# A change to a kernel

A Trainium2 kernel in Tile for eight cores. Each change is traced through the code before it is run; then its result is given, and at the end why.

## The inputs

From the reference program:

~~~python
D_MODEL = 1024
BATCH = 1
SEQ = 2048
DEPTH = 1
HEAD_DIM = 64
ATTN_WIDTH = 3 * D_MODEL // 4
N_ATTN_HEADS = ATTN_WIDTH // HEAD_DIM
CONV_WIDTH = D_MODEL - ATTN_WIDTH
MIX_WIDTH = ATTN_WIDTH + CONV_WIDTH
IN_WIDTH = 4 * ATTN_WIDTH + 4 * CONV_WIDTH
CONV_K = 3
DILATED_PATTERNS = ((128, 1), (512, 4), (2048, 16))
BLOCK = 128
ROPE_THETA = 10000.0
NORM_EPS = 1e-6
kernel_name = "hybrid_dilated_attn_shortconv_layer"
_drawn_inputs = setup_float32
def setup_float32(seed: int = 0) -> dict:
    key = jax.random.key(0)
    ks = jax.random.split(key, 6)
    x = jax.random.normal(ks[0], (BATCH, SEQ, D_MODEL), jnp.float32)
    norm_pre_g = 1.0 + 0.01 * jax.random.normal(ks[1], (D_MODEL,), jnp.float32)
    w_in = jax.random.normal(ks[2], (D_MODEL, IN_WIDTH), jnp.float32) * D_MODEL ** -0.5
    conv_w = jax.random.normal(ks[3], (CONV_K, CONV_WIDTH), jnp.float32) * CONV_K ** -0.5
    w_out = jax.random.normal(ks[4], (MIX_WIDTH, D_MODEL), jnp.float32) * MIX_WIDTH ** -0.5
    norm_post_g = 1.0 + 0.01 * jax.random.normal(ks[5], (D_MODEL,), jnp.float32)
    return {"x": x, "norm_pre_g": norm_pre_g, "w_in": w_in, "conv_w": conv_w,
            "w_out": w_out, "norm_post_g": norm_post_g}
def setup_float32(seed=0):
    import zlib
    import numpy as np
    out = dict(_drawn_inputs(seed))
    spreads = {}
    factors = {'norm_pre_g': 3.561, 'norm_post_g': 7.66}
    for name, (base, spread) in spreads.items():
        noise = np.random.default_rng([zlib.crc32(name.encode()), seed]).standard_normal(out[name].shape)
        drawn = base * np.exp(spread * noise) if base else spread * noise
        out[name] = __import__('jax').numpy.asarray(drawn.astype(out[name].dtype))
    for name, factor in factors.items():
        out[name] = (out[name] * factor).astype(out[name].dtype)
    return out
def setup_inputs():
    return {k: jnp.asarray(v).astype(jnp.bfloat16) for k, v in setup_float32(0).items()}
~~~

## The kernel

This version passes the check below. Parts that the changes do not touch are left out, as marked.

~~~python
import numpy as np
import ml_dtypes
from concourse import mybir
import concourse.bass as bass
BF = mybir.dt.bfloat16
F32 = mybir.dt.float32
ACTF = mybir.ActivationFunctionType
ALU = mybir.AluOpType
NPBF = ml_dtypes.bfloat16
SHIFT = 24.0
LO, HI = float(NPBF(np.exp(-70.0))), float(NPBF(np.exp(70.0)))
def input_shard_spec():
    return {}
def _consts():
    pos = np.arange(2048, dtype=np.float64)
    inv = 10000.0 ** (-np.arange(32, dtype=np.float64) * 2.0 / 64)
    ang = inv[:, None] * pos[None, :]
    cos = np.tile(np.cos(ang), (4, 1))
    s = np.sin(ang)
    sin = np.concatenate([-s, s, -s, s], 0)
    cs = np.stack([cos, sin], 1).astype(NPBF)
    perm = np.zeros((128, 128))
# ... lines 23 to 25 left out
    sq = np.stack([ident, perm], 1).astype(NPBF)
    k = np.arange(128)[:, None]
    def masks(q1, q4):
        on = (q4[None] - k) % 4 == 0
        return [k <= q1[None], (k <= q4[None]) * (1 + on), k >= q1[None], (k >= q4[None]) * 1 + on, on]
    tabs = []
    for par in range(2):
        a, i = np.divmod(np.arange(64), 32)
        R, c = np.divmod(np.arange(64), 8)
        tabs.append(np.concatenate(masks(64 * a + 32 * par + i, 16 * R + 8 * par + c)
                                   + masks(np.arange(128), np.arange(128)), 1))
    maskb = np.stack(tabs, 0).astype(NPBF)
# ... lines 38 to 49 left out
def _exact_consts():
    ang = np.arange(2048, dtype=np.float64)[:, None] * (10000.0 ** (-np.arange(32, dtype=np.float64) * 2.0 / 64))[None]
    c, s = np.cos(ang), np.sin(ang)
    rp = np.concatenate([c, c, -s, s], 1).astype(np.float32)
    qi = np.arange(128)[:, None]
    kj = np.arange(256)[None]
    ok = (qi + 128 - kj >= 0) & (qi + 128 - kj <= 128)
    mk = np.stack([ok, ok & (kj >= 128)], 0)
    return rp, np.where(mk, 0.0, -1e30).astype(np.float32), np.eye(128).astype(NPBF)
def exact_path(tc, ins, out):
# ... lines 60 to 62 left out
    qkv = nc.dram_tensor("e_qkv", [2048, 2304], BF)
    gz = nc.dram_tensor("e_gz", [2048, 1280], F32)
    uz = nc.dram_tensor("e_uz", [2050, 256], F32)
    num = nc.dram_tensor("e_num", [3, 2048, 768], F32)
    md = nc.dram_tensor("e_md", [3, 2048, 24], F32)
    with tc.sbuf_pool(name="ec", bufs=1) as ec:
        idn = ec.tile([128, 128], BF, name="e_idn")
        nc.sync.dma_start(out=idn[:], in_=id_d[:, :])
        g8 = ec.tile([128, 1024], BF, name="e_g")
        nc.sync.dma_start(out=g8[:], in_=ins["norm_pre_g"].rearrange("(o d) -> o d", o=1).broadcast_to([128, 1024]))
        gp = ec.tile([128, 1024], BF, name="e_gp")
        nc.sync.dma_start(out=gp[:], in_=ins["norm_post_g"].rearrange("(o d) -> o d", o=1).broadcast_to([128, 1024]))
        cw = ec.tile([128, 3, 256], BF, name="e_cw")
        for j in range(3):
            nc.sync.dma_start(out=cw[:, j, :], in_=ins["conv_w"][j:j + 1, :].broadcast_to([128, 256]))
        mh = ec.tile([128, 1], F32, name="e_mh")
        nc.vector.memset(mh[:], -0.5)
        zr = ec.tile([2, 256], F32, name="e_zr")
        nc.vector.memset(zr[:], 0.0)
        nc.sync.dma_start(out=uz[0:2, :], in_=zr[:])
        def rms(wkp, xt):
            sq = wkp.tile([128, 1024], F32, name="e_sq")
            ss = wkp.tile([128, 1], F32, name="e_ss")
            nc.scalar.activation(sq[:], xt, ACTF.Square, accum_out=ss[:])
            nc.vector.tensor_scalar(ss[:], ss[:], 1.0 / 1024, 1e-6, op0=ALU.mult, op1=ALU.add)
            nc.gpsimd.tensor_tensor(ss[:], ss[:], mh[:], op=ALU.pow)
            return ss
        def silu(wkp, z, n, name):
            th = wkp.tile([128, n], F32, name=name)
            nc.scalar.activation(th[:], z, ACTF.Tanh, scale=0.5)
            nc.vector.tensor_scalar(th[:], th[:], 0.5, 0.5, op0=ALU.mult, op1=ALU.add)
            nc.vector.tensor_tensor(th[:], th[:], z, op=ALU.mult)
            return th
        with tc.sbuf_pool(name="e1", bufs=1) as e1, tc.psum_pool(name="ep1", bufs=2) as ep:
            wi = e1.tile([128, 8, 4096], BF, name="e_wi")
            nc.sync.dma_start(out=wi[:], in_=ins["w_in"].rearrange("(k p) e -> p k e", p=128))
            with tc.For_i(0, 16, 1) as i:
                r0 = i * 128
                xt = e1.tile([128, 1024], BF, name="e_x")
                nc.sync.dma_start(out=xt[:], in_=x[bass.ds(r0, 128), :])
                rp = e1.tile([128, 4, 32], F32, name="e_rp")
                nc.sync.dma_start(out=rp[:], in_=rp_d[bass.ds(r0, 128), :].rearrange("p (a f) -> p a f", a=4))
                rs = rms(e1, xt[:])
                h = e1.tile([128, 1024], BF, name="e_h")
                nc.vector.scalar_tensor_tensor(h[:], xt[:], rs[:], g8[:], op0=ALU.mult, op1=ALU.mult)
                hT = e1.tile([128, 8, 128], BF, name="e_hT")
                for k in range(8):
                    tp = ep.tile([128, 128], BF, name="e_tp")
                    nc.tensor.transpose(tp[:], h[:, 128 * k:128 * k + 128], idn[:])
                    nc.vector.tensor_copy(hT[:, k, :], tp[:])
                z = e1.tile([128, 4096], F32, name="e_z")
                for e in range(8):
                    ps = ep.tile([128, 512], F32, name="e_ps")
# ... lines 116 to 118 left out
                ro = e1.tile([128, 2304], BF, name="e_ro")
                zv = z[:, 0:1536].rearrange("p (h a f) -> p h a f", a=2, f=32)
                t1 = e1.tile([128, 24, 2, 32], F32, name="e_t1")
                t2 = e1.tile([128, 24, 2, 32], F32, name="e_t2")
# ... lines 123 to 128 left out
                go = e1.tile([128, 1280], F32, name="e_go")
# ... lines 130 to 133 left out
                u = e1.tile([128, 256], F32, name="e_u")
                nc.vector.tensor_tensor(u[:], z[:, 3072:3328], z[:, 3584:3840], op=ALU.mult)
                nc.sync.dma_start(out=uz[bass.ds(r0 + 2, 128), :], in_=u[:])
        for pi, d in enumerate((1, 4, 16)):
            with tc.sbuf_pool(name=f"e2_{d}", bufs=1) as e2, tc.psum_pool(name=f"ep2_{d}", bufs=2) as ep:
                nb = 16 // d
                with tc.For_i(0, 16, 1) as u:
                    res = u // nb
                    blk = u % nb
                    fst = (nb - blk) // nb
                    def rows(t, s, c0, c1):
                        return t[bass.ds(s, 128, d), c0:c1]
                    mk = e2.tile([128, 256], F32, name="e_mk")
# ... lines 147 to 149 left out
                    qc = e2.tile([128, 2304], BF, name="e_qc")
                    nc.sync.dma_start(out=qc[:], in_=rows(qkv, cur, 0, 2304))
                    kp = e2.tile([128, 1536], BF, name="e_kp")
                    nc.sync.dma_start(out=kp[:], in_=rows(qkv, prv, 768, 2304))
                    nm = e2.tile([128, 768], F32, name="e_nm")
                    mo = e2.tile([128, 24], F32, name="e_mo")
                    for h2 in range(6):
                        tp = ep.tile([128, 3, 128], BF, name="e_tq")
                        for j, src in enumerate((qc[:, 128 * h2:128 * h2 + 128], kp[:, 128 * h2:128 * h2 + 128], qc[:, 768 + 128 * h2:896 + 128 * h2])):
                            nc.tensor.transpose(tp[:, j, :], src, idn[:])
                        qk = e2.tile([128, 3, 128], BF, name="e_qk")
                        nc.vector.tensor_copy(qk[:], tp[:])
                        for hh in range(2):
                            hd = 2 * h2 + hh
                            pr = slice(64 * hh, 64 * hh + 64)
                            sp_ = ep.tile([128, 256], F32, name="e_sp")
                            nc.tensor.matmul(sp_[:], qk[pr, 0, :], qk[pr, 1:3, :].rearrange("p a k -> p (a k)"), start=True, stop=True)
                            s = e2.tile([128, 256], F32, name="e_s")
                            nc.vector.scalar_tensor_tensor(s[:], sp_[:], 0.125, mk[:], op0=ALU.mult, op1=ALU.add)
                            nc.vector.reduce_max(mo[:, hd:hd + 1], s[:], axis=mybir.AxisListType.X)
                            ng = e2.tile([128, 1], F32, name="e_ng")
                            nc.vector.tensor_scalar(ng[:], mo[:, hd:hd + 1], -1.0, None, op0=ALU.mult)
                            p = e2.tile([128, 256], BF, name="e_p")
                            nc.scalar.activation(p[:], s[:], ACTF.Exp, bias=ng[:], accum_out=mo[:, 12 + hd:13 + hd])
                            pt = ep.tile([128, 2, 128], BF, name="e_pt")
                            for j in range(2):
                                nc.tensor.transpose(pt[:, j, :], p[:, 128 * j:128 * j + 128], idn[:])
                            pT = e2.tile([128, 2, 128], BF, name="e_pT")
                            nc.vector.tensor_copy(pT[:], pt[:])
                            op_ = ep.tile([128, 64], F32, name="e_op")
# ... lines 180 to 184 left out
        with tc.sbuf_pool(name="e3", bufs=1) as e3, tc.psum_pool(name="ep3", bufs=2) as ep:
            wo = e3.tile([128, 8, 1024], BF, name="e_wo")
            nc.sync.dma_start(out=wo[:], in_=ins["w_out"].rearrange("(k p) d -> p k d", p=128))
            with tc.For_i(0, 16, 1) as i:
                r0 = i * 128
                nm = e3.tile([128, 3, 768], F32, name="e_nm3")
                mo = e3.tile([128, 3, 24], F32, name="e_mo3")
# ... lines 192 to 194 left out
                go = e3.tile([128, 1280], F32, name="e_go3")
                nc.sync.dma_start(out=go[:], in_=gz[bass.ds(r0, 128), :])
                us = e3.tile([128, 3, 256], F32, name="e_us")
                for j in range(3):
                    nc.sync.dma_start(out=us[:, j, :], in_=uz[bass.ds(r0 + j, 128), :])
                xt = e3.tile([128, 1024], BF, name="e_x3")
                nc.sync.dma_start(out=xt[:], in_=x[bass.ds(r0, 128), :])
                mx = e3.tile([128, 12], F32, name="e_mx")
                nc.vector.tensor_tensor(mx[:], mo[:, 0, 0:12], mo[:, 1, 0:12], op=ALU.max)
                nc.vector.tensor_tensor(mx[:], mx[:], mo[:, 2, 0:12], op=ALU.max)
                w = e3.tile([128, 3, 12], F32, name="e_w")
                D = e3.tile([128, 12], F32, name="e_D")
                t = e3.tile([128, 12], F32, name="e_t")
# ... lines 208 to 216 left out
                o = e3.tile([128, 12, 64], F32, name="e_o")
# ... lines 218 to 225 left out
                mix = e3.tile([128, 1024], BF, name="e_mix")
# ... lines 227 to 232 left out
                mT = e3.tile([128, 8, 128], BF, name="e_mT")
                for k in range(8):
                    tp = ep.tile([128, 128], BF, name="e_tp3")
                    nc.tensor.transpose(tp[:], mix[:, 128 * k:128 * k + 128], idn[:])
                    nc.vector.tensor_copy(mT[:, k, :], tp[:])
                y = e3.tile([128, 1024], F32, name="e_y")
                for hf in range(2):
                    ps = ep.tile([128, 512], F32, name="e_ps3")
# ... lines 241 to 245 left out
                ot = e3.tile([128, 1024], BF, name="e_ot")
                nc.vector.tensor_tensor(ot[:], y[:], xt[:], op=ALU.add)
                nc.sync.dma_start(out=out[bass.ds(r0, 128), :], in_=ot[:])
def kernel(tc, ins, outs):
    nc = tc.nc
    out = outs[0][0]
    with tc.sbuf_pool(name="fl", bufs=1) as fl:
        bsum = fl.tile([1, 1], F32, name="bsum")
        bint = fl.tile([1, 1], mybir.dt.int32, name="bint")
        main_path(tc, ins, out, bsum, bint)
        bad = nc.values_load(bint[:], min_val=0, max_val=1)
        with tc.If(bad != 0):
            exact_path(tc, ins, out)
def main_path(tc, ins, out, bsum, bint):
# ... lines 260 to 262 left out
    cs_d, sq_d, mb_d, sel_d, pair_d, hm_d = [
        nc.inline_tensor(a, name=f"cst{i}") for i, a in enumerate(_consts())
    ]
    pid = nc.sync.partition_id()
# ... lines 267 to 277 left out
    ):
        xo = sb.tile([128, 2, 1024], BF, name="xo")
# ... lines 280 to 283 left out
        xh = sb.tile([8, 1024], BF, name="xh")
        hm = sb.tile([8, 1], F32, name="hm")
        cs = sb.tile([128, 2, 2048], BF, name="cs")
        sq = sb.tile([128, 2, 128], BF, name="sq")
# ... lines 288 to 290 left out
        g8 = sb.tile([14, 128], BF, name="g8")
        nc.scalar.dma_start(out=g8[0:8, :], in_=ins["norm_pre_g"].rearrange("(k p) -> k p", k=8))
        nc.scalar.dma_start(out=g8[8:14, :], in_=conv_w.rearrange("j (a p) -> (j a) p", p=128))
        wgc = sb.tile([128, 8, 1792], BF, name="wgc")
# ... lines 295 to 297 left out
        wqkv = sb.tile([128, 3, 8, 128], BF, name="wqkv")
# ... lines 299 to 309 left out
        mh = sb.tile([128, 1], F32, name="mh")
        nc.vector.memset(mh[:], -0.5)
        nsh = sb.tile([128, 1], F32, name="nsh")
        nc.vector.memset(nsh[:], -SHIFT)
        one8 = sb.tile([8, 1], F32, name="one8")
        nc.vector.memset(one8[:], 1.0)
        V1 = sb.tile([128, 16, 192], BF, name="V1")
        V4 = sb.tile([128, 16, 192], BF, name="V4")
        nc.gpsimd.memset(V1[:, :, 64:128], 1.0)
        ho = sb.tile([128, 2, 1024], BF, name="ho")
        wu = sb.tile([128, 512], BF, name="wu")
        nc.vector.memset(wu[:], 0.0)
        for i in range(10):
            wps = pst.tile([128, 512], F32, name="s")
            nc.tensor.matmul(wps[:], wu[:, 0:128], wu[:], start=True, stop=True)
        ssq = [sb.tile([128, 1], F32, name=f"ss{a}") for a in range(2)]
        rr = [sb.tile([128, 1], F32, name=f"rr{a}") for a in range(2)]
# ... lines 327 to 331 left out
        gps = pst.tile([128, 14], BF, name="s")
        nc.tensor.transpose(gps[:], g8[:], ident[0:14, 0:14])
        gT = sb.tile([128, 8], F32, name="gT")
        nc.vector.tensor_copy(gT[:], gps[:, 0:8])
        cwT = sb.tile([128, 6], F32, name="cwT")
        nc.vector.tensor_scalar(cwT[:], gps[:, 8:14], 0.5, None, op0=ALU.mult)
        hT = sb.tile([128, 8, 4, 66], BF, name="hT")
        for a in range(2):
            for k4 in range(2):
                tp = pst.tile([128, 4, 128], BF, name="s")
# ... lines 342 to 352 left out
        ev = [sb.tile([128, 8, 512], BF, name=f"ev{t}") for t in range(4)]
        rc = [sb.tile([128, 8, 64], BF, name=f"rc{t}") for t in range(3)]
        rq = [sb.tile([128, 8, 32], BF, name=f"rq{u}") for u in range(2)]
        dn = [sb.tile([8, 96], BF, name=f"dn{t}") for t in range(3)]
        dq = [sb.tile([8, 64 - 32 * u], BF, name=f"dq{u}") for u in range(2)]
        bad8 = sb.tile([1, 8, 5], BF, name="bad8")
        badc = sb.tile([8, 5], F32, name="badc")
        with tc.collective(replica_groups=[list(range(8))],
                           shared_outs=[e[:] for e in ev + rc + dn + rq + dq + [bad8]], sems=15) as cc:
            mb = sb.tile([128, 960], BF, name="mb")
            sel = sb.tile([8, 14, 128], BF, name="sel")
            pair = sb.tile([128, 2, 128], F32, name="pair")
            wo = sb.tile([128, 8, 1024], BF, name="wo")
            gp = sb.tile([128, 512], BF, name="gp")
            xr = sb.tile([128, 3, 512], BF, name="xr")
            gq = sb.tile([128, 256], BF, name="gq")
            xq = sb.tile([128, 2, 256], BF, name="xq")
            mq = sb.tile([128, 2, 320], BF, name="mq")
            def gather(t):
                n = cc.remote_dma_broadcast_einops(ev[t][:], hT[:, :, t, 2:66], remote_sem=cc.sems[t],
                                                   repeat="R p k f -> S p k (R f)")
                cc.wait_inc(cc.sems[t], n, acquire=[ev[t][:]])
            def load_qv(m):
                nc.gpsimd.dma_start(out=wqkv[:, m, :, 0:64],
                                    in_=w_in[:, bass.ds(offag + 768 * m, 64)].rearrange("(k p) e -> p k e", p=128))
                nc.gpsimd.dma_start(out=wqkv[:, m, :, 64:128],
                                    in_=w_in[:, bass.ds((pidg // 2) * 128 + 64 + 768 * m, 64)].rearrange("(k p) e -> p k e", p=128))
            def load_rope(eng, h):
                eng.dma_start(out=cs[:, :, 512 * h:512 * h + 512], in_=cs_d[:, :, 512 * h:512 * h + 512])
            def load_w(eng, a, b):
                eng.dma_start(out=wgc[:, :, a:b], in_=wgc_src[:, :, a:b])
            def load_wo(a):
                nc.sync.dma_start(out=wo[:, a:a + 4, :], in_=w_out.rearrange("(k p) d -> p k d", p=128)[:, a:a + 4, :])
            def load_out():
                nc.sync.dma_start(out=pair[:], in_=pair_d[:, :, :])
                for h in range(2):
                    nc.sync.dma_start(out=gp[64 * h:64 * h + 64, :], in_=ins["norm_post_g"][512 * h:512 * h + 512].rearrange("(o d) -> o d", o=1).broadcast_to([64, 512]))
                    nc.sync.dma_start(out=xr[64 * h:64 * h + 64, :, :],
                                      in_=x[0:1536, :].rearrange("(t n) d -> n t d", t=3)[bass.ds(pid * 64, 64), :, 512 * h:512 * h + 512])
            def load_last():
                nc.sync.dma_start(out=mq[:], in_=mb_d.rearrange("u p f -> p u f")[:, :, 0:320])
                for h in range(4):
                    nc.sync.dma_start(out=gq[32 * h:32 * h + 32, :], in_=ins["norm_post_g"][256 * h:256 * h + 256].rearrange("(o d) -> o d", o=1).broadcast_to([32, 256]))
                    nc.sync.dma_start(out=xq[32 * h:32 * h + 32, :, :],
                                      in_=x[bass.ds(pid * 64 + 1536, 64), 256 * h:256 * h + 256].rearrange("(u i) d -> i u d", u=2))
            ssh = sb.tile([8, 1], F32, name="ssh")
            hh = sb.tile([8, 1024], BF, name="hh")
            rh = sb.tile([8, 1], F32, name="rh")
            def halo():
                nc.scalar.activation(hh[:], xh[:], ACTF.Square, accum_out=ssh[:])
                nc.vector.tensor_scalar(rh[:], ssh[:], 1.0 / 1024, 1e-6, op0=ALU.mult, op1=ALU.add)
                nc.gpsimd.tensor_tensor(rh[:], rh[:], mh[0:8, :], op=ALU.pow)
                nc.vector.tensor_scalar(hh[:], xh[:], rh[:], hm[:], op0=ALU.mult, op1=ALU.mult)
            def halo_t():
                tph = pst.tile([128, 8, 8], BF, name="s")
                for k in range(8):
                    nc.tensor.transpose(tph[:, k, :], hh[:, 128 * k:128 * k + 128], ident[0:8, 0:8])
                nc.vector.tensor_tensor(hT[:, :, :, 0:2], tph[:].rearrange("p k (t i) -> p k t i", t=4),
                                        gT[:].unsqueeze(2).unsqueeze(3).to_broadcast([128, 8, 4, 2]), op=ALU.mult)
            sg = sb.tile([128, 6, 256], BF, name="sg")
            hTo = hT[:, :, :, 2:66]
            def silu2(dst, ps):
                th = w1.tile([128, 256], F32, name="th")
                nc.scalar.activation(th[:], ps, ACTF.Tanh, scale=0.5)
                nc.vector.scalar_tensor_tensor(dst, th[:], 1.0, ps, op0=ALU.add, op1=ALU.mult)
            def gate(i):
                ps = pst.tile([128, 512], F32, name="s")
                for k in range(8):
                    nc.tensor.matmul(ps[:, 0:256], wgc[:, k, 128 * i:128 * i + 128], hTo[:, k], start=(k == 0), stop=(k == 7))
                silu2(sg[:, i, :], ps[:, 0:256])
            cv = sb.tile([128, 2, 256], BF, name="cv")
            def conv(a):
                def proj(c, halo):
                    ps = pm.tile([128, 512], F32, name="mm")
                    n = 264 if halo else 256
                    for k in range(8):
                        nc.tensor.matmul(ps[:, 0:n], wgc[:, k, 768 + 256 * c + 128 * a:768 + 256 * c + 128 * a + 128],
                                         hT[:, k] if halo else hTo[:, k], start=(k == 0), stop=(k == 7))
                    return ps[:, 0:n]
                ch = proj(0, True)
                chs = w1.tile([128, 264], F32, name="chs")
# ... lines 434 to 436 left out
                u = w1.tile([128, 4, 66], F32, name="u")
                nc.vector.tensor_tensor(u[:].rearrange("p t i -> p (t i)"), chs[:], c_c, op=ALU.mult)
                y = w1.tile([128, 4, 64], F32, name="y")
# ... lines 440 to 444 left out
                y2 = w1.tile([128, 256], F32, name="y2")
# ... lines 446 to 448 left out
                sgc = w1.tile([128, 256], F32, name="sgc")
# ... lines 450 to 452 left out
            K = sb.tile([128, 2048], BF, name="K")
            Qs = [sb.tile([128, 512], BF, name=f"Q{t}") for t in range(4)]
            def proj_pieces(t):
                def pr(m):
                    ps = pm.tile([128, 512], F32, name="mm")
                    for k in range(8):
                        nc.tensor.matmul(ps[:], wqkv[:, m, k, :], ev[t][:, k, :], start=(k == 0), stop=(k == 7))
                    z = wk.tile([128, 512], BF, name="z")
                    nc.scalar.activation(z[:], ps[:], ACTF.Copy)
                    t1 = wk.tile([128, 512], BF, name="t1")
                    nc.vector.tensor_tensor(t1[:], z[:], cs[:, 0, 512 * t:512 * t + 512], op=ALU.mult)
                    return z, t1
                def rot(z, t1):
                    pr_ = pm.tile([128, 512], F32, name="mm")
                    nc.tensor.matmul(pr_[:], perm, z[:], start=True, stop=True)
                    t2 = wk.tile([128, 512], BF, name="t2")
                    nc.vector.tensor_tensor(t2[:], pr_[:], cs[:, 1, 512 * t:512 * t + 512], op=ALU.mult)
                    return t1, t2
                zk = pr(1)
                yield
                pv = pm.tile([128, 512], F32, name="mm")
                def vv(j):
                    for k in range(8):
                        nc.tensor.matmul(pv[:, 128 * j:128 * j + 128], ev[t][:, k, 128 * j:128 * j + 128], wqkv[:, 2, k, :],
                                         start=(k == 0), stop=(k == 7))
# ... lines 478 to 494 left out
                Q = Qs[t]
# ... lines 496 to 507 left out
            def attn_pieces(t):
                Q = Qs[t]
                oA = po.tile([128, 512], F32, name="oA")
                oB = po.tile([128, 256], F32, name="oB")
                first = [True, True]
                QA, QB, KA, KB = Q[0:64, :], Q[64:128, :], K[0:64, :], K[64:128, :]
                def scores(blocks, nA, m, aoff, moff):
                    n, nB = len(blocks), nA // 2
                    sA = pst.tile([128, 512], F32, name="s")
                    sB = pst.tile([128, 256], F32, name="s")
                    for i, (ks, vt, qa, qb) in enumerate(blocks):
                        nc.tensor.matmul(sA[0:m, nA * i:nA * i + nA], KA[:, ks], QA[:, qa], start=True, stop=True)
                        nc.tensor.matmul(sB[0:m, nB * i:nB * (i + 1)], KB[:, ks], QB[:, qb], start=True, stop=True)
                    pA = pp.tile([128, 512], BF, name="pA")
                    pB = pp.tile([128, 256], BF, name="pB")
                    nc.scalar.activation(pA[0:m, 0:nA * n], sA[0:m, 0:nA * n], ACTF.Exp, scale=0.125, bias=nsh[0:m, :])
                    a = pA[0:m, 0:n * nA].rearrange("p (b q) -> p b q", b=n)
                    nc.vector.tensor_tensor(a, a, mb[0:m, 320 + aoff:320 + aoff + nA].unsqueeze(1).to_broadcast([m, n, nA]), op=ALU.mult)
                    nc.scalar.activation(pB[0:m, 0:nB * n], sB[0:m, 0:nB * n], ACTF.Exp, scale=0.125, bias=nsh[0:m, :])
                    b = pB[0:m, 0:n * nB].rearrange("p (b q) -> p b q", b=n)
                    nc.vector.tensor_tensor(b, b, mb[0:m, moff:moff + nB].unsqueeze(1).to_broadcast([m, n, nB]), op=ALU.mult)
                    return pA, pB
                def pvs(p, blocks, nA, m):
                    pA, pB = p
                    for i, (ks, vt, qa, qb) in enumerate(blocks):
                        nc.tensor.matmul(oA[:, qa], vt[0:m, 0:128], pA[0:m, nA * i:nA * i + nA], start=first[0], stop=False, skip_group_check=True)
                        first[0] = False
                    for i, (ks, vt, qa, qb) in enumerate(blocks):
                        nc.tensor.matmul(oB[:, qb], vt[0:m, 64:192], pB[0:m, nA // 2 * i:nA // 2 * (i + 1)], start=first[1], stop=False, skip_group_check=True)
                        first[1] = False
                S_ = slice
                c0 = 4 * t
                def d1(bs, d):
                    return [(S_(128 * (b - d), 128 * (b - d) + 128), V1[:, b - d, :], S_(128 * (b - c0), 128 * (b - c0) + 128), S_(64 * (b - c0), 64 * (b - c0) + 64)) for b in bs]
                def d4(tk):
                    return [(S_(512 * tk + r, 512 * tk + 512, 4), V4[:, 4 * tk + r, :], S_(r, 512, 4), S_(r, 256, 4)) for r in range(4)]
                jobs = [(d1(range(c0, c0 + 4), 0), 128, 128, 0, 0),
                        (d1(range(max(c0, 1), c0 + 4), 1), 128, 128, 256, 128)]
                for tk in range(t + 1):
                    g = min(t - tk, 2)
                    jobs.append((d4(tk), 128, 128, (128, 384, 512)[g], (64, 192, 256)[g]))
                ps = {}
                for i in range(len(jobs) + 2):
                    if i < len(jobs):
                        ps[i] = scores(*jobs[i])
                    if i >= 2:
                        pvs(ps.pop(i - 2), *jobs[i - 2][:3])
                    if i >= 1:
                        yield
                tA = wk.tile([128, 512], BF, name="tA")
                tB = wk.tile([128, 256], BF, name="tB")
# ... lines 559 to 564 left out
                n += cc.remote_dma_broadcast_einops(dn[t][:, 64:96], tB[0:1, :], remote_sem=s_, rearrange="R p (S f) -> S (R p) f")
                cc.wait_inc(s_, n, acquire=[rc[t][:], dn[t][:]])
                yield
            def out_pieces(t):
                cl = wk.tile([8, 96], BF, name="cl")
                nc.vector.tensor_scalar(cl[:], dn[t][:], LO, HI, op0=ALU.max, op1=ALU.min)
                rdb = wk.tile([8, 96], BF, name="rdb")
# ... lines 572 to 574 left out
                m1 = wk.tile([128, 6, 64], BF, name="m1")
                nc.vector.tensor_tensor(m1[:], rc[t][:, 0:6, :], sg[:, :, 64 * t:64 * t + 64], op=ALU.mult)
                yield
                rb = pm.tile([128, 6, 64], F32, name="mm")
# ... lines 579 to 583 left out
                mx = wk.tile([128, 6, 64], BF, name="mx")
                nc.vector.tensor_tensor(mx[:], m1[:], rb[:], op=ALU.mult)
                yield
                yp = pm.tile([128, 512], F32, name="mm")
# ... lines 588 to 591 left out
                ne = wk.tile([8, 96], BF, name="ne")
                nc.vector.scalar_tensor_tensor(ne[:], cl[:], 1.0, dn[t][:], op0=ALU.mult, op1=ALU.not_equal, accum_out=badc[:, t:t + 1])
                jk = w1.tile([128, 512], BF, name="jk")
                sy = wk.tile([128, 1], F32, name="sy")
                nc.scalar.activation(jk[:], yp[:], ACTF.Square, accum_out=sy[:])
                f0 = wk.tile([128, 512], BF, name="f0")
                nc.vector.tensor_tensor(f0[:], yp[:], gp[:], op=ALU.mult)
                yield
                p1 = pst.tile([128, 1], F32, name="s")
                nc.tensor.matmul(p1[:], pair[:, 0, :], sy[:], start=True, stop=True)
                ry = wk.tile([128, 1], F32, name="ry")
                nc.vector.tensor_scalar(ry[:], p1[:], 1.0 / 1024, 1e-6, op0=ALU.mult, op1=ALU.add)
                nc.gpsimd.tensor_tensor(ry[:], ry[:], mh[:], op=ALU.pow)
                fo = wk.tile([128, 512], BF, name="fo")
# ... lines 606 to 609 left out
            def store(t):
                for h in range(2):
                    nc.sync.dma_start(out=out[512 * t:512 * t + 512, 512 * h:512 * h + 512].rearrange("(r i) d -> i r d", i=64),
                                      in_=ev[t][64 * h:64 * h + 64])
            def attn_last():
                Q = Qs[3]
                KA, KB, QB = K[0:64, :], K[64:128, :], Q[64:128, :]
                acc = {}
                def scores(u, blocks, m, moff):
                    n = len(blocks)
                    nq = 256 // n
                    res = []
                    sides = [(KA, Q[0:64, 256 * u:256 * u + 256], mq[0:m, u, moff:moff + nq], "pA")]
                    if u == 0:
                        sides.append((KB, QB, mb[0:m, moff:moff + nq], "pB"))
                    ss = [pst.tile([128, 256], F32, name="s") for _ in sides]
                    for i, (ks, vt, qb) in enumerate(blocks):
                        for s_, (k_, q_, _, _) in zip(ss, sides):
                            nc.tensor.matmul(s_[0:m, nq * i:nq * i + nq], k_[:, ks], q_[:, qb], start=True, stop=True)
                    for s_, (_, _, mk, nm) in zip(ss, sides):
                        p = pp.tile([128, 512 if nm == "pA" else 256], BF, name=nm)
                        nc.scalar.activation(p[0:m, 0:256], s_[0:m, :], ACTF.Exp, scale=0.125, bias=nsh[0:m, :])
                        a = p[0:m, 0:256].rearrange("p (b q) -> p b q", b=n)
                        nc.vector.tensor_tensor(a, a, mk.unsqueeze(1).to_broadcast([m, n, nq]), op=ALU.mult)
                        res.append(p)
                    return res
                def pvs(ps, u, blocks, m):
                    nq = 256 // len(blocks)
                    for side, p in enumerate(ps):
                        key = (u, side)
                        if key not in acc:
                            acc[key] = [po.tile([128, 512 if side == 0 else 256], F32, name="oA" if side == 0 else "oB"), True]
                        o = acc[key]
                        for i, (ks, vt, qb) in enumerate(blocks):
                            nc.tensor.matmul(o[0][:, qb], vt[0:m, 64 * side:64 * side + 128], p[0:m, nq * i:nq * i + nq],
                                             start=o[1], stop=False, skip_group_check=True)
                            o[1] = False
                def send(u):
                    tA = wk.tile([128, 512], BF, name="tA")
                    nc.vector.tensor_copy(tA[0:65, 0:256], acc[(u, 0)][0][0:65, 0:256])
                    s_ = cc.sems[7 if u == 0 else 13]
                    n = cc.remote_dma_broadcast_einops(rq[u][0:64], tA[0:64, 0:256], remote_sem=s_, rearrange="R p (S f) -> S p R f")
                    n += cc.remote_dma_broadcast_einops(dq[u][:, 0:32], tA[64:65, 0:256], remote_sem=s_, rearrange="R p (S f) -> S (R p) f")
                    if u == 0:
                        tB = wk.tile([128, 256], BF, name="tB")
                        nc.scalar.activation(tB[:], acc[(0, 1)][0][:], ACTF.Copy)
                        n += cc.remote_dma_broadcast_einops(rq[0][64:128], tB[64:128, :], remote_sem=s_, rearrange="R p (S f) -> S p R f")
                        n += cc.remote_dma_broadcast_einops(dq[0][:, 32:64], tB[0:1, :], remote_sem=s_, rearrange="R p (S f) -> S (R p) f")
                        cc.wait_inc(s_, n, acquire=[rq[0][:], dq[0][:]])
                    else:
                        cc.wait_inc(s_, n, acquire=[rq[1][0:64], dq[1][:]])
                S_ = slice
                def d1(bs, d):
                    return [(S_(128 * (b - d), 128 * (b - d) + 128), V1[:, b - d, :], S_(64 * (b - 12), 64 * (b - 12) + 64)) for b in bs]
                def d4(tk):
                    return [(S_(512 * tk + r, 512 * tk + 512, 4), V4[:, 4 * tk + r, :], S_(r, 256, 4)) for r in range(4)]
                kinds = [(d1(range(12, 16), 0), 128, 0), (d1(range(12, 16), 1), 128, 128)]
                kinds += [(d4(tk), 128, (64, 192, 256)[min(3 - tk, 2)]) for tk in range(4)]
                jobs = [(u,) + k for u in range(2) for k in kinds]
                ps = {}
                for i in range(len(jobs) + 2):
                    if i < len(jobs):
                        ps[i] = scores(*jobs[i])
                    if i >= 2:
                        pvs(ps.pop(i - 2), *jobs[i - 2][:3])
                    if i == 7:
                        send(0)
                    if i == len(jobs) + 1:
                        send(1)
                    if i >= 1:
                        yield
            def out_last(u):
                w = 64 - 32 * u
                cl = wk.tile([8, 96], BF, name="cl")
                nc.vector.tensor_scalar(cl[:, 0:w], dq[u][:], LO, HI, op0=ALU.max, op1=ALU.min)
                if u == 0:
                    rdl.append(sb.tile([8, 96], BF, name="rdl"))
                rd = rdl[0]
                with nc.allow_low_precision("bf16 reciprocal of a bf16 sum"):
                    nc.vector.reciprocal(rd[:, 64 * u:64 * u + w], cl[:, 0:w])
                nc.vector.tensor_copy(m1x[u][64:128, :, :], rq[u][0:64, 6:8, :])
                m1 = wk.tile([128, 6, 64], BF, name="m1")
                c_ = slice(192 + 32 * u, 224 + 32 * u)
                nc.vector.tensor_tensor(m1[0:64, :, 0:32], rq[u][0:64, 0:6, :], sg[0:64, :, c_], op=ALU.mult)
                nc.vector.tensor_tensor(m1[64:128, 0:4, 0:32], rq[0][64:128, u::2, :], sg[64:128, 0:4, c_], op=ALU.mult)
                nc.vector.tensor_tensor(m1[64:128, 4:6, 0:32], m1x[u][64:128, :, :], sg[64:128, 4:6, c_], op=ALU.mult)
                yield
                rb = pm.tile([128, 6, 32], F32, name="mm")
                for i in range(6):
                    nc.tensor.matmul(rb[:, i, :], sel[:, i, :], rd[:, 64 * u:64 * u + 32], start=True, stop=(i >= 4), skip_group_check=True)
                    if i < 4:
                        nc.tensor.matmul(rb[:, i, :], sel[:, 6 + 2 * i + u, :], rd[:, 32:64], start=False, stop=True, skip_group_check=True)
                mx = wk.tile([128, 6, 64], BF, name="mx")
                nc.vector.tensor_tensor(mx[:, :, 0:32], m1[:, :, 0:32], rb[:], op=ALU.mult)
                yield
                yp = pm.tile([128, 256], F32, name="mm")
                for i in (6, 7, 0, 1, 2, 3, 4, 5):
                    lhs = mx[:, i, 0:32] if i < 6 else cv[:, i - 6, c_]
                    for h in range(4):
                        nc.tensor.matmul(yp[32 * h:32 * h + 32, :], lhs, wo[:, i, 256 * h:256 * h + 256], start=(i == 6), stop=(i == 5), skip_group_check=True,
                                         tile_position=(0, 32 * h))
                ne = wk.tile([8, 96], BF, name="ne")
                nc.vector.scalar_tensor_tensor(ne[:, 0:w], cl[:, 0:w], 1.0, dq[u][:], op0=ALU.mult, op1=ALU.not_equal, accum_out=badc[:, 3 + u:4 + u])
                if u:
                    bp = pm.tile([1, 5], F32, name="mm")
                    nc.tensor.matmul(bp[:], one8[:], badc[:], start=True, stop=True)
                jk = w1.tile([128, 512], BF, name="jk")
                sy = wk.tile([128, 1], F32, name="sy")
                nc.scalar.activation(jk[:, 0:256], yp[:], ACTF.Square, accum_out=sy[:])
                f0 = wk.tile([128, 512], BF, name="f0")
                nc.vector.tensor_tensor(f0[:, 0:256], yp[:], gq[:], op=ALU.mult)
                yield
                p1 = pst.tile([128, 1], F32, name="s")
                nc.tensor.matmul(p1[:], pair[:, 1, :], sy[:], start=True, stop=True)
                ry = wk.tile([128, 1], F32, name="ry")
                nc.vector.tensor_scalar(ry[:], p1[:], 1.0 / 1024, 1e-6, op0=ALU.mult, op1=ALU.add)
                nc.gpsimd.tensor_tensor(ry[:], ry[:], mh[:], op=ALU.pow)
                fo = wk.tile([128, 512], BF, name="fo")
                nc.vector.scalar_tensor_tensor(fo[:, 0:256], f0[:, 0:256], ry[:], xq[:, u, :], op0=ALU.mult, op1=ALU.add)
                n = cc.remote_dma_broadcast_einops(last(u), fo[:, 0:256], remote_sem=cc.sems[11 if u == 0 else 14], repeat="R p f -> S p R f")
                cc.wait_inc(cc.sems[11 if u == 0 else 14], n, acquire=[last(u)])
                if u:
                    bs = sb.tile([1, 5], BF, name="bs")
                    nc.vector.tensor_copy(bs[:], bp[:])
                    n = cc.remote_dma_broadcast_einops(bad8[:], bs[:], remote_sem=cc.sems[12], repeat="R p f -> S p R f")
                    cc.wait_inc(cc.sems[12], n, acquire=[bad8[:]])
                    nc.vector.tensor_reduce(bsum[:], bad8[:].rearrange("p r f -> p (r f)"), axis=mybir.AxisListType.X, op=ALU.add)
                    nc.vector.tensor_scalar(bint[:], bsum[:], 0.0, None, op0=ALU.is_gt)
                yield
            rdl = []
            m1x = [sb.tile([128, 2, 32], BF, name=f"m1x{u}") for u in range(2)]
            def last(u):
                return ev[3][:].rearrange("p r f -> p (r f)")[:, 2048 * u:2048 * u + 2048].rearrange("p (r f) -> p r f", r=8)
            def store_last(u):
                for h in range(4):
                    nc.sync.dma_start(out=out[1536:2048, 256 * h:256 * h + 256].rearrange("(r v i) d -> i v r d", v=2, i=32)[:, u],
                                      in_=last(u)[32 * h:32 * h + 32])
            with tc.manual_schedule(engines={mybir.EngineType.PE, mybir.EngineType.Pool, mybir.EngineType.SP, mybir.EngineType.DVE}):
                A = [attn_pieces(t) for t in range(3)] + [attn_last()]
                P = [proj_pieces(t) for t in range(4)]
                O = [out_pieces(t) for t in range(3)] + [out_last(0), out_last(1)]
                C = [conv(a) for a in range(2)]
                env = {f"{n}{i}": g for n, gs in (("A", A), ("P", P), ("O", O), ("C", C)) for i, g in enumerate(gs)}
                def run(order):
                    for w in order.split():
                        if w[0] == "G":
                            gate(int(w[1]))
                        else:
                            next(env[w])
                def warm(n):
                    for i in range(n):
                        wps = pst.tile([128, 512], F32, name="s")
                        nc.tensor.matmul(wps[:], wu[:, 0:128], wu[:], start=True, stop=True)
# ... lines 763 to 765 left out
                load_w(nc.gpsimd, 384, 768)
                nc.gpsimd.dma_start(out=mb[:], in_=mb_d[bass.ds(pidg % 2, 1), :, :].rearrange("o p f -> p (o f)"))
                gather(1)
                load_rope(nc.gpsimd, 1)
                run("G0 G1 P0 G2 P0 P0 P0 G3 P0")
                halo()
                run("G4 G5")
                load_w(nc.sync, 768, 1280)
                load_w(nc.sync, 1280, 1792)
                run("A0")
                gather(2)
                run("P1")
                halo_t()
                run("A0 P1 A0 P1 C0 P1 C0 A0 C0 P1 A0 C0")
                load_rope(nc.sync, 2)
                nc.sync.dma_start(out=sel[:], in_=sel_d[:, :, :])
                load_wo(4)
                load_wo(0)
                load_out()
                run("C1 A1")
                gather(3)
                run("P2 C1 A1 P2 C1 A1 P2 C1 O0 A1 P2 O0 A1 P2 O0")
                load_rope(nc.sync, 3)
                run("A2 P3 A1 O0 A2 P3 A2")
                store(0)
                load_last()
                run("P3 A2 O1 P3 A2 O1 P3 A2 O1 A3 A2 A3 O1 A3")
                store(1)
                run("A3 A3 O2 A3 A3 O2 A3 O2 A3 A3 O2")
                store(2)
                run("O3 A3 O3 A3 O3 A3 O3")
                store_last(0)
                warm(4)
                run("O4")
                warm(2)
                run("O4")
                warm(2)
                run("O4 O4")
                store_last(1)
                left = {k: len(list(g)) for k, g in env.items()}
                assert not any(left.values()), left
~~~

## The check

Each version is built for the chip and then run in the instruction-level simulator with its race detector on. The run must end, and the outputs must be finite and agree with the reference within bounds. A version can fail by a data race, a semaphore race, a deadlock, NaN or inf, wrong values, a read of memory that it has not written, or a refusal by the build. The simulator fills memory that was never written with NaN and refuses most reads of bytes that still belong to an earlier tile. Tile gives a tile its slot at its first write; tiles of one tag take their slots in the order in which the code first writes them, while other ready work may be reordered; a deadlock over slots is found when the kernel is built.

## Change 1, to the kernel above

~~~diff
--- before.py
+++ after.py
@@ -367,7 +367,7 @@
             xr = sb.tile([128, 3, 512], BF, name="xr")
             gq = sb.tile([128, 256], BF, name="gq")
             xq = sb.tile([128, 2, 256], BF, name="xq")
-            mq = sb.tile([128, 2, 320], BF, name="mq")
+            mq = sb.tile([128, 3, 320], BF, name="mq")
             def gather(t):
                 n = cc.remote_dma_broadcast_einops(ev[t][:], hT[:, :, t, 2:66], remote_sem=cc.sems[t],
                                                    repeat="R p k f -> S p k (R f)")
@@ -390,7 +390,8 @@
                     nc.sync.dma_start(out=xr[64 * h:64 * h + 64, :, :],
                                       in_=x[0:1536, :].rearrange("(t n) d -> n t d", t=3)[bass.ds(pid * 64, 64), :, 512 * h:512 * h + 512])
             def load_last():
-                nc.sync.dma_start(out=mq[:], in_=mb_d.rearrange("u p f -> p u f")[:, :, 0:320])
+                nc.sync.dma_start(out=mq[:, 0::2, :], in_=mb_d.rearrange("u p f -> p u f")[:, :, 0:320])
+                nc.sync.dma_start(out=mq[:, 1:2, :], in_=mb_d.rearrange("u p f -> p u f")[:, bass.ds(pid % 2, 1), 0:320])
                 for h in range(4):
                     nc.sync.dma_start(out=gq[32 * h:32 * h + 32, :], in_=ins["norm_post_g"][256 * h:256 * h + 256].rearrange("(o d) -> o d", o=1).broadcast_to([32, 256]))
                     nc.sync.dma_start(out=xq[32 * h:32 * h + 32, :, :],
@@ -616,32 +617,26 @@
                 KA, KB, QB = K[0:64, :], K[64:128, :], Q[64:128, :]
                 acc = {}
                 def scores(u, blocks, m, moff):
-                    n = len(blocks)
-                    nq = 256 // n
-                    res = []
-                    sides = [(KA, Q[0:64, 256 * u:256 * u + 256], mq[0:m, u, moff:moff + nq], "pA")]
-                    if u == 0:
-                        sides.append((KB, QB, mb[0:m, moff:moff + nq], "pB"))
-                    ss = [pst.tile([128, 256], F32, name="s") for _ in sides]
+                    sides = [(KA, Q[0:64, 256 * u:256 * u + 256])] + ([(KB, QB)] if u == 0 else [])
+                    ns = len(sides)
+                    s_ = pst.tile([128, ns, 256], F32, name="s")
                     for i, (ks, vt, qb) in enumerate(blocks):
-                        for s_, (k_, q_, _, _) in zip(ss, sides):
-                            nc.tensor.matmul(s_[0:m, nq * i:nq * i + nq], k_[:, ks], q_[:, qb], start=True, stop=True)
-                    for s_, (_, _, mk, nm) in zip(ss, sides):
-                        p = pp.tile([128, 512 if nm == "pA" else 256], BF, name=nm)
-                        nc.scalar.activation(p[0:m, 0:256], s_[0:m, :], ACTF.Exp, scale=0.125, bias=nsh[0:m, :])
-                        a = p[0:m, 0:256].rearrange("p (b q) -> p b q", b=n)
-                        nc.vector.tensor_tensor(a, a, mk.unsqueeze(1).to_broadcast([m, n, nq]), op=ALU.mult)
-                        res.append(p)
-                    return res
-                def pvs(ps, u, blocks, m):
-                    nq = 256 // len(blocks)
+                        for h, (k_, q_) in enumerate(sides):
+                            nc.tensor.matmul(s_[:, h, 64 * i:64 * i + 64], k_[:, ks], q_[:, qb], start=True, stop=True, skip_group_check=True)
+                    p = pp.tile([128, 512], BF, name="pA")
+                    nc.scalar.activation(p[:, 0:256 * ns], s_[:].rearrange("p h q -> p (h q)"), ACTF.Exp, scale=0.125, bias=nsh[:])
+                    a = p[:, 0:256 * ns].rearrange("p (h b q) -> p h b q", h=ns, b=4)
+                    mk = mq[:, 0:2, moff:moff + 64] if u == 0 else mq[:, 2:3, moff:moff + 64]
+                    nc.vector.tensor_tensor(a, a, mk.unsqueeze(2).to_broadcast([128, ns, 4, 64]), op=ALU.mult)
+                    return [p[:, 256 * h:256 * h + 256] for h in range(ns)]
+                def pvs(ps, u, blocks, m, moff):
                     for side, p in enumerate(ps):
                         key = (u, side)
                         if key not in acc:
                             acc[key] = [po.tile([128, 512 if side == 0 else 256], F32, name="oA" if side == 0 else "oB"), True]
                         o = acc[key]
                         for i, (ks, vt, qb) in enumerate(blocks):
-                            nc.tensor.matmul(o[0][:, qb], vt[0:m, 64 * side:64 * side + 128], p[0:m, nq * i:nq * i + nq],
+                            nc.tensor.matmul(o[0][:, qb], vt[:, 64 * side:64 * side + 128], p[:, 64 * i:64 * i + 64],
                                              start=o[1], stop=False, skip_group_check=True)
                             o[1] = False
                 def send(u):
@@ -667,16 +662,17 @@
                 kinds += [(d4(tk), 128, (64, 192, 256)[min(3 - tk, 2)]) for tk in range(4)]
                 jobs = [(u,) + k for u in range(2) for k in kinds]
                 ps = {}
-                for i in range(len(jobs) + 2):
+                depth = 3
+                for i in range(len(jobs) + depth):
                     if i < len(jobs):
                         ps[i] = scores(*jobs[i])
-                    if i >= 2:
-                        pvs(ps.pop(i - 2), *jobs[i - 2][:3])
-                    if i == 7:
+                    if i >= depth:
+                        pvs(ps.pop(i - depth), *jobs[i - depth])
+                    if i == 5 + depth:
                         send(0)
-                    if i == len(jobs) + 1:
+                    if i == 11 + depth:
                         send(1)
-                    if i >= 1:
+                    if i >= depth - 1:
                         yield
             def out_last(u):
                 w = 64 - 32 * u
@@ -791,11 +787,11 @@
                 load_last()
                 run("P3 A2 O1 P3 A2 O1 P3 A2 O1 A3 A2 A3 O1 A3")
                 store(1)
-                run("A3 A3 O2 A3 A3 O2 A3 O2 A3 A3 O2")
+                run("A3 A3 O2 A3 O2 A3 O2 A3 A3 O2")
                 store(2)
-                run("O3 A3 O3 A3 O3 A3 O3")
+                run("A3 O3 A3 O3 A3 A3 O3 O3")
                 store_last(0)
-                warm(4)
+                warm(5)
                 run("O4")
                 warm(2)
                 run("O4")
~~~

### Trace

1. The hunks in order.
 - `mq` grows from `[128, 2, 320]` to `[128, 3, 320]` bf16, which is 640 more bytes per partition.
 - `load_last` fills `mq` with two sync DMAs: slots 0 and 2, then slot 1 at `pid % 2`.
 - `scores` in `attn_last` uses one PSUM tile `[128, ns, 256]` of tag "s" for both sides. It has one Exp, one mask multiply and one `pA` tile, and no `pB`.
 - `pvs` takes `moff` too and reads 256-column slices.
 - The job loop uses `depth = 3`, and the sends and yields move.
 - The run strings move A3 steps, and `warm(4)` becomes `warm(5)`.

2. Mask contents. `mq[:, 0::2, :]` on size 3 names slots 0 and 2, shape [128, 2, 320], and the source is parities 0 and 1. Slot 1 gets `mb_d` at `pid % 2`. Formerly u=0 side A read parity 0, side B read `mb` (loaded from `mb_d[bass.ds(pidg % 2, 1)]`), and u=1 read parity 1. Now u=0 reads `mq[:, 0:2]` = (parity 0, pid parity) and u=1 reads `mq[:, 2:3]` = parity 1. These are the same masks. The offsets 0, 64, 128, 192 and 256 each name one of five 64-column masks, and 256 + 64 = 320 stays inside. The two DMAs write disjoint slots, and `load_last()` precedes the first A3 in the code. The contents match.

3. Job indices. `jobs` entries are `(u, blocks, m, moff)`. `pvs(ps, u, blocks, m, moff)` receives all four through `*jobs[i - depth]`. Every job has four blocks and m = 128, so nq = 64 agrees with the literal 64. Trips: i=0 scores job 0; i=3 scores job 3, then consumes job 0; i=8 consumes job 5, the last of u=0, and 5 + 3 = 8 calls `send(0)`; i=14 consumes job 11, and 11 + 3 = 14 calls `send(1)`. Both accumulators are complete when sent.

4. Yield count. i runs 0 to 14 and yields for i ≥ 2, so 13 yields. The A3 steps are 3 in the unchanged line, 6 in the line after `store(1)`, and 4 in the one after `store(2)`: 3 + 6 + 4 = 13. O2 and O3 each keep four steps. `send(0)` falls in the 7th A3 step (i=8) and the first O3 comes after 10, so `rq[0]` is waited for before its first read. `send(1)` falls in the 13th, before O4. The assertion on `left` holds.

5. Slots. Does a fourth `pA` in flight close a cycle? The pool's `bufs` lies in omitted lines. If three slots exist, Exp of job 3 waits for `pvs` of job 0. Those matmuls stand on PE right after the score matmuls of job 3, which do not need that Exp. Their inputs need the mask multiply of job 0, earlier on DVE. No cycle arises for three slots; other depths cannot be formed here.

6. Operand shapes. The u=0 score tile takes 2 · 256 · 4 = 2048 bytes, exactly one PSUM bank, so Exp reads 512 columns of one bank. The multiply has one partition dimension and three free ones (h, b, q), with `mk` at steps 320, 0 and 1, all in SBUF and starting at partition 0. The Trainium skill describes the two-tensor instruction as having three 3-D patterns and the operand layout as 4-D; three free dimensions fit that.

7. `has_written` in the shared bank. Each score matmul is a single-shot `start=True, stop=True`. On the page "PSUM — Partial Sum Buffer" the Trainium skill says a first matmul clears bits over the bank but not data. Nothing accumulates in this tile, so clearing the neighbour's bits does no harm to values.

8. Concurrent PE writes to that bank. The lines are `for h, (k_, q_) in enumerate(sides):` and `nc.tensor.matmul(s_[:, h, 64 * i:64 * i + 64], k_[:, ks], q_[:, qb], ...)`. Side 0 has `KA = K[0:64, :]` and `Q[0:64, ...]`; side 1 has `KB = K[64:128, :]` and `QB = Q[64:128, :]`. The contraction is 64 rows in both, starting at partition 0 and partition 64. On the page "TensorE: Matmul & The Clock Gate" the Trainium skill says that the tile's row comes from where the SBUF operands start, and that matmuls in distinct row groups run concurrently. So these are two different row tiles.

9. First trip at u=0, job 0: i=0, h=0 writes columns 0–63 of the bank from rows 0–63 of the array; h=1 writes columns 256–319 of the same bank from rows 64–127. i=1 then writes 64–127 and 320–383, and so on to eight matmuls alternating between row tiles. All write 128 partitions, hence all four quadrants of one bank. Is there an order between them?

10. Tile orders two TensorE instructions by the queue alone, and that does not separate row tiles. The PSUM page of the Trainium skill says different row tiles may not access one bank at the same time, that software must synchronise them, and that such writes raise a collision or give wrong sums, from four columns up with an error. Here each matmul has 64 columns. Disjoint columns do not help, since the conflict is by bank and quadrant. No semaphore stands between the pair, and nothing reads until the Exp.

11. Comparison with the old form: `ss = [pst.tile([128, 256], F32, name="s") for _ in sides]` gave each side its own PSUM tile, therefore its own bank, so the concurrent row tiles never met. The removed separation was what kept the pair apart. For u=1, `ns` is 1 and only KA is used, so those jobs are clean; the u=0 jobs, six in number, each issue four such pairs.

12. The accumulators in `pvs` read `vt[:, ...]` and `p` on all 128 partitions, so they use the full array height; side 0 and side 1 have separate `oA` and `oB`. No row-tile conflict arises there. `warm(5)` only adds one more dead matmul into tag "s".

13. Weighing. Masks, indices, yields and sends close. One fault stands: in every u=0 job of `attn_last`, alternating matmuls on row tiles 0–63 and 64–127 write one PSUM bank with nothing ordering them. It is met at the first A3 step, on every schedule, since PE follows the written order. The forecast is a PSUM bank conflict, reported as a data race; the residual doubt is whether the checker models concurrency between row tiles.

Verdict before the run: it fails with a data race (chance of passing: 14 in 100).

### Result

The version failed with a data race.

~~~text
concourse.bass_interp.WorkerRaceCondition: Worker process crashed during simulation: 2 (exit code 1), 4 (exit code 1), 6 (exit code 1), 7 (exit code 1), 8 (exit code 1)
Worker 2 raised bass_rust.PsumBankConflict: PSUM bank conflict (core 1): PE WRITE(s_1216) and the earlier PE WRITE(s_1216) both use PSUM bank 3, partitions 0-31, and nothing orders them: the earlier instruction is PE instruction #1193 and engine PE is only synchronized with PE instructions through #1143. PSUM collision: two Tensor Engine matmuls from different row tiles (stationary operands at SBUF partitions 0 and 64, tiling mode 64x128) write the same PSUM bank quadrant (partitions 0-127 and 0-127) without ordering. The PE array runs different row tiles of one tiling mode concurrently; on tr [cut]
Prior Instruction I-1217 :  PE Matmult wait:S[DVE_88]>=112 out=[dt.float32@s_1216_set:[[512, 128], [1, 64]]] in=[dt.bfloat16@Q3_270_set:[[512, 64], [1, 64]], dt.bfloat16@K_266_set+1536:[[2048, 64], [1, 128]]] start_tensor_calc=True stop_tensor_calc=True tile_size=(64, 128) tile_position=(0, 0) ldweights=False  layer=timed_kernel
Current Instruction I-1218 :  PE Matmult wait:S[DVE_88]>=114 out=[dt.float32@s_1216_set+256:[[512, 128], [1, 64]]] in=[dt.bfloat16@Q3_270_set+32768:[[512, 64], [1, 64]], dt.bfloat16@K_266_set+132608:[[2048, 64], [1, 128]]] start_tensor_calc=True stop_tensor_calc=True tile_size=(64, 128) tile_position=(64, 0) ldweights=False  layer=timed_kernel
Prior Instruction Traceback:
File "kernel.py", line 255, in kernel
main_path(tc, ins, out, bsum, bint)
File "kernel.py", line 788, in main_path
run("P3 A2 O1 P3 A2 O1 P3 A2 O1 A3 A2 A3 O1 A3")
File "kernel.py", line 754, in run
next(env[w])
File "kernel.py", line 668, in attn_last
~~~

## Trying a fix

Steps 8 to 10 found it: I-1217 at `tile_position=(0, 0)` and I-1218 at `(64, 0)` write `s_1216`, bank 3, PE-synchronized only through #1143. Zero-padded queries make both contractions 128 rows, without another bank. The message is cut; no other printed pair repeats the slip.

~~~diff
--- before.py
+++ after.py
@@ -615,8 +615,11 @@
             def attn_last():
                 Q = Qs[3]
-                KA, KB, QB = K[0:64, :], K[64:128, :], Q[64:128, :]
+                KA = K[0:64, :]
+                qz = wu[:].rearrange("p (h q) -> p h q", h=2)
+                nc.vector.tensor_copy(qz[0:64, 0, :], Q[0:64, 0:256])
+                nc.vector.tensor_copy(qz[64:128, 1, :], Q[64:128, 0:256])
                 acc = {}
                 def scores(u, blocks, m, moff):
-                    sides = [(KA, Q[0:64, 256 * u:256 * u + 256])] + ([(KB, QB)] if u == 0 else [])
+                    sides = [(K, qz[:, 0, :]), (K, qz[:, 1, :])] if u == 0 else [(KA, Q[0:64, 256:512])]
                     ns = len(sides)
                     s_ = pst.tile([128, ns, 256], F32, name="s")
~~~

Both u=0 sides use the whole array height, so queue order is enough, and zeros cancel the other head. `wu` is already zero and holds exactly two 256-column halves; later `warm` matmuls read finite values into unread tiles. Space, slots and yields stay unchanged. The remaining risks are a left-out use of `wu`, which is unlikely to matter, and a fault in the new depth or mask loads that the collision hid. Chance of passing: 83 in 100.

The patched version passed the check.

The pass confirms the cure: both u=0 sides now use one row tile, so queue order suffices, and the shared tile, single Exp and single multiply stay. It gives up the overlap of the two 64-row matmuls and adds two copies. That `wu` still holds zeros rests partly on left-out lines, as the forecast allowed. No other printed place needs mending. `depth = 3` and the mask loads were not tested alone; the patched version was not run on a chip.

## Why change 1 failed

Different row tiles may not access one PSUM bank at once, and software must order them; the rule is on the PSUM page of the Trainium skill. Tile gives two TensorE writes queue order only. Before the change, a `[128, 256]` tile per side, padded to a bank, kept the pair apart.

A run on a chip would be affected: the PSUM page measured error 1004 for such pairs from four fp32 columns per matmul, and these write 64. This kernel on a chip: not run.

The trace in hindsight. The forecast was right. Steps 8 to 11 decided it and hold, and step 9's first pair is the pair printed. Step 5 rested on the unprinted slot count of the `pA` pool and said so; the runs show only that the slots in use suffice, not how many there are. The result settles step 13's doubt: the checker does model concurrent row tiles. Step 6's view that three free dimensions fit is borne out by the patched version, which still multiplies operands of shape `[128, 2, 4, 64]` for u=0.

To carry over. When a change puts the outputs of several matmuls into one PSUM bank, check the start partitions and heights of their operands: matmuls from partitions 0 and 64 with 64-row contractions, for example, are different row tiles. Where such outputs come from different row tiles of one tiling mode and cover the same partitions, they need separate banks, an explicit order, or one common row tile, as zero padding to the full 128 rows gives here, even for disjoint columns.
